# A change to a kernel

A Trainium2 kernel in raw Bass. Each change is traced through the code before it is run; then its result is given, and at the end why.

## The inputs

From the reference program:

~~~python
D_MODEL = 2048
BATCH = 1
SEQ = 256
DEPTH = 1
HEAD_DIM = 128
BRANCH_W = D_MODEL // 2
N_BRANCH = 3
NSA_HEADS = BRANCH_W // HEAD_DIM
NSA_KV_HEADS = NSA_HEADS // 4
NSA_GROUP = NSA_HEADS // NSA_KV_HEADS
CMP_BLOCK = 32
CMP_STRIDE = 16
SEL_BLOCK = 64
SEL_TOPK = 16
WINDOW = 512
Q_BLOCK = 128
SEL_QCHUNK = 16
SB_HEADS = BRANCH_W // HEAD_DIM
HG_DK = 128
HG_DV = 128
HG_HEADS = BRANCH_W // HG_DV
HG_CHUNK = 64
D_FF = 256 * ((8 * D_MODEL // 3 + 255) // 256)
CONV_W = 3
REL_BUCKETS = 32
REL_MAX_DIST = 128
EPS = 1e-6
NEG = -1e30
TINY = 1e-30
NSA_Q = NSA_HEADS * HEAD_DIM
NSA_KV = NSA_KV_HEADS * HEAD_DIM
NSA_GATE = 3 * NSA_HEADS
SB_W = SB_HEADS * HEAD_DIM
HG_KW = HG_HEADS * HG_DK
HG_VW = HG_HEADS * HG_DV
SPLIT_SIZES = (NSA_Q,) + (NSA_KV,) * 6 + (NSA_GATE,) + (SB_W,) * 3 + (HG_KW, HG_KW, HG_VW, HG_VW, N_BRANCH * D_MODEL)
IN_COLS = sum(SPLIT_SIZES)
N_HEADS = 4
BRANCH_WIDTH = N_HEADS * HEAD_DIM
N_BRANCHES = 4
DIFF_DIM = HEAD_DIM // 2
IDX_HEADS = 16
def setup_inputs(seed=0):
    out = dict(first_inputs(seed))
    for name, value in second_inputs(seed + 1).items():
        if name != "x":
            out[name + "_2"] = value
    return out
def setup_inputs(seed=0):
    import zlib
    import numpy as np
    out = dict(_drawn_inputs(seed))
    spreads = {}
    factors = {'norm_attn': 3.96,
     'nsa_q_gain': 8.0,
     'nsa_k_gain': 8.0,
     'cmp_pos': 8.0,
     'rel_bias': 7.347,
     'hg_norm_gain': 8.0,
     'norm_ffn': 4.158,
     'conv_b': 4.206,
     'diff_lq1_2': 64.0,
     'diff_lk1_2': 6.183,
     'diff_lq2_2': 42.048,
     'diff_lk2_2': 31.096,
     'diff_subln_w_2': 42.788,
     'norm_w_2': 3.713,
     'fox_b_f_2': 8.0}
    for name, (base, spread) in spreads.items():
        noise = np.random.default_rng([zlib.crc32(name.encode()), seed]).standard_normal(out[name].shape)
        drawn = base * np.exp(spread * noise) if base else spread * noise
        out[name] = jnp.asarray(drawn.astype(out[name].dtype))
    for name, factor in factors.items():
        out[name] = (out[name] * factor).astype(out[name].dtype)
    return out
~~~

## The kernel

This version passes the check below. Parts that the changes do not touch are left out, as marked.

~~~python
from contextlib import ExitStack
import math
import concourse.bass as bass
import numpy as np
from concourse import mybir
F32 = mybir.dt.float32
F32R = mybir.dt.float32r
I32 = mybir.dt.int32
ALU = mybir.AluOpType
ACT = mybir.ActivationFunctionType
AX = mybir.AxisListType.X
T = 256
P = 128
D = 2048
KT = D // P
HEADS = 8
KV = 2
# ... lines 18 to 31 left out
RING = 4
# ... lines 33 to 39 left out
BLK = BT * P
N_NSA = 21
N_SB = 24
N_SB1 = 8
N_HG = 32
N_CW = 4
WOVEN = (0, 1, 0, 0, 1, 0)
N_G = 16
N_Y = 8
N_O = 16
N_UP = 2 * FT
N_DN = FT
N_B = 57
N_Z = 16
N_Y2 = 4
# ... lines 55 to 58 left out
B_HG = B_SB2 + N_SB - N_SB1
B_G = B_HG + N_HG
B_G0 = B_G + 2 * N_G
B_Y = B_G0 + N_G
B_O = B_Y + 3 * N_Y
B_UP = B_O + N_O
B_DN = B_UP + N_UP
B_B = B_DN + N_DN
B_Z = B_B + N_B
B_G2 = B_Z + N_Z
# ... lines 69 to 76 stand in the diff
        if g <= n < g + 4:
            return g
    return None
def plain_end(n, end):
    return min([g for g in V_GROUPS if g > n] + [end])
def use(n):
    v = 2 * sum(n >= g + 4 for g in V_GROUPS)
    if n < B_WOVEN + len(WOVEN):
        return n - v - WOVEN[:max(0, n - B_WOVEN)].count(0)
    if n <= B_DN:
        return n - v - N_CW
    return n - v - N_CW - N_DN - max(0, min(n - B_Y2, 4 * N_Y2))
# ... lines 89 to 116 left out
BK = 66
def build(nc, wstream, xT_d, const_d, vec_d, tab_d, hot_d, out):
    bias_d = nc.dram_tensor("bias_scratch", (N_BROW, P, PITCH), F32, kind="Internal").ap()
# ... lines 120 to 126 stand in the diff
        o_raw = base
        o_hi = o_raw + RING * BLK * 4
        o_hh = o_hi + RING * BLK * 4
# ... lines 130 to 132 left out
        top = [o_small]
        def at(name, shape, offset, dt=F32):
            return nc.alloc_sbuf_tensor_at(name, shape, dt, offset=offset)
        def small(name, cols, dt=F32):
            t = at(name, [P, cols], top[0], dt)
            top[0] += (cols * 4 + 31) // 32 * 32
            return t
        raw = [at(f"raw{i}", [P, BLK], o_raw + i * BLK * 4) for i in range(RING)]
        whi = [at(f"whi{i}", [P, BLK], o_hi + i * BLK * 4, F32R) for i in range(RING)]
        wlo = [at(f"wlo{i}", [P, BLK], o_raw + i * BLK * 4, F32R) for i in range(RING)]
        HX = at("HX", [P, 2 * KT, T], o_hh, F32R)
        HH, HL = HX[:, 0:KT, :], HX[:, KT:2 * KT, :]
        XR = at("XR", [P, KT, T], o_hh)
        A = at("arena", [P, 92, T], o_ar)
        SCR = at("scratch", [P, KT * T], o_ar + 76 * TILE)
        XT = at("XT", [P, KT, T], o_ar + 76 * TILE)
        GL = at("GL", [P, KT * T], o_hl)
# ... lines 150 to 164 left out
        ACTX = at("ACTX", [P, 2, FT, T], o_ar, F32R)
        ACTH, ACTL = ACTX[:, 0, :, :], ACTX[:, 1, :, :]
        cbuf = at("cbuf", [P, 2, 2, T], o_ar + 88 * TILE)
        YH = at("YH", [P, 16, T], o_ar + 40 * TILE, F32R)
        YL = at("YL", [P, 16, T], o_ar + 58 * TILE, F32R)
# ... lines 170 to 177 left out
        cst = small("cst", N_CONST)
        vec = small("vec", N_VEC)
        negge = small("negge", P, F32R)
        ones_r = small("ones_r", P, F32R)
# ... lines 182 to 194 stand in the diff
        lsf = small("lsf", 5 * 8)
# ... lines 196 to 203 stand in the diff
            return cst[:, c:c + n]
        ones, ident = ones_r[:, :].bitcast(F32), C(C_ID)
        gps = [ctx.enter_context(nc.psum_tensor(f"gemm{i}", [P, 512], F32)) for i in range(2)]
        M = ctx.enter_context(nc.psum_tensor("mix", [P, 6, 512], F32))
# ... lines 208 to 211 left out
        def early_bank(r, j):
            if r == 0:
                return gps[j % 8][:, :] if j % 8 < 2 else M[:, (1, 2, 3, 4, 0, 5)[j % 8 - 2], :]
            return gps[(use((0, B_UP, B_B)[r]) + j) % 2][:, :] if j % 6 < 2 else M[:, j % 6 - 1, :]
        def y_banks(u):
# ... lines 217 to 222 stand in the diff
 sq_ready sq_sum acc_ready xg_ready xg_h xg_l f_taps hp_ready rstd_ready ss_ready ln_ready fin_out hh_ready h_ready
 fin_sq warm_zero hi_ready lo_ready hi_piece lo_piece x_high x_low gemm_done evac_done
 act_step dve_step g0_sig
 nsa_qk blk_f blk_h blk_l gelu_act gelu_dve
 cmp_ready cmp_mm v_half gexp gate_ready
 bias_in0 bias_in1
# ... lines 229 to 235 stand in the diff
 y_f y_h y_l out_done
 att_s att_logit att_max att_exp att_p att_pt att_ptc att_o att_out
 head_sq sum_hi head_ss head_rstd""".split()
# ... lines 239 to 244 stand in the diff
        raw_in = [ctx.enter_context(nc.semaphore(f"raw_in{i}")) for i in range(RING)]
        bias_in = [s["bias_in0"], s["bias_in1"]]
        class Step:
            def __init__(self, eng, sem):
                self.eng, self.sem, self.n, self.it, self.per = eng, sem, 0, 0, 0
            def mark(self, ins):
                ins.then_inc(self.sem, 1)
                self.n += 1
                return ins
            def hold(self):
                self.eng.wait_ge(self.sem, self.n + self.it * self.per)
# ... lines 256 to 258 left out
        def blocks(eng, n0, count, body, step=None, per=0):
            loops = count // RING
            if loops > 1:
                with eng.Fori(0, loops) as it:
                    if step:
                        step.it, step.per = it, per * RING
                        began = step.n
                    for j in range(RING):
                        body(it * RING + (n0 + j), (n0 + j) % RING, it + (n0 + j) // RING, it * RING + j, j)
                    if step:
                        assert step.n - began == per * RING, (step.n - began, per)
                if step:
                    step.it, step.per = 0, 0
                    step.n = began + per * RING * loops
                done = loops * RING
            else:
                done = 0
            for j in range(done, count):
                body(n0 + j, (n0 + j) % RING, (n0 + j) // RING, j, j)
# ... lines 278 to 292 left out
        def pick(view, i):
            if isinstance(i, int):
                return view[i]
            return view[bass.ds(i, 1), :, :].rearrange("o p t -> (o p) t")
# ... lines 297 to 337 left out
        MG2, tmp2 = tiles(16, 32), (tiles(32, 36), tiles(36, 40))
        block = ctx.enter_context(nc.Block())
        @block.sync
        def _(sp):
            def load(n, slot):
                g = group_of(n) if isinstance(n, int) else None
                if g is None:
                    sp.dma_start(raw[slot][:, :], pick(wstream, stream_index(n))).then_inc(raw_in[slot], 16)
                    return
                four, to = fourth(n - g), raw[slot][:, :].rearrange("p (c x) -> p c x", c=4)
                if g == B_V0:
                    sp.dma_start(to[:, 0:2, :], wstream[g - 2:g, :, four].rearrange("c p x -> p c x")).then_inc(v0_sem(slot), 16)
                    src, to = wstream[g + 2:g + 4, :, four].rearrange("c p x -> p c x"), to[:, 2:4, :]
                else:
                    src = wstream[g:g + 4, :, four].rearrange("c p x -> p c x")
                sp.dma_start(to, src).then_inc(raw_in[slot], 16)
            def reload(n, slot, turn, i, j):
                sp.wait_ge(s["gemm_done"], n + 1)
                load(n + RING, slot)
            def reloads(a, b):
                while a < b:
                    n = 4 if group_of(a + RING) else plain_end(a + RING, b + RING) - RING - a
# ... lines 360 to 371 stand in the diff
                sp.dma_start(raw[n][:, fourth(k)], wstream[n][:, fourth(k)]).then_inc(piece_sem(n, k), 16)
            load_x(0, 2, x_in[0])
            sp.dma_start(vec[:, 0:V_QG], vec_d[:, 0:V_QG]).then_inc(s["gains_in"], 16)
# ... lines 375 to 383 left out
            sp.dma_start(raw[3][:, 0:1024], wstream[3][:, 0:1024]).then_inc(half_in, 16)
            sp.dma_start(raw[3][:, 1024:2048], wstream[3][:, 1024:2048]).then_inc(raw_in[3], 16)
            blocks(sp, 0, RING, reload)
            sp.dma_start(vec[:, V_QG:], vec_d[:, V_QG:]).then_inc(s["const_in"], 16)
            sp.dma_start(cst[:, C_ID:], const_d[:, C_ID:]).then_inc(s["const_in"], 16)
            for n in range(RING, 3 * RING):
                reload(n, n % RING, n // RING, 0, 0)
            reloads(3 * RING, B_WOVEN - RING)
# ... lines 392 to 401 stand in the diff
                             ).then_inc(s["out_done"], 16)
            sp.wait_ge(s["out_done"], (len(OUT_AT) - 1) * 16)
        @block.gpsimd
        def _(pool):
# ... lines 406 to 418 left out
                pool.dma_start(btile[i % 2][:, 0:T], flat[:, 127:127 + T]).then_inc(bias_in[i % 2], 16)
                pool.dma_start(btile[i % 2][:, T:SEG], flat[:, 255:255 + P]).then_inc(bias_in[i % 2], 16)
# ... lines 421 to 428 stand in the diff
                return slice(4 * k, 4 * k + 4)
            for h in range(HEADS):
# ... lines 431 to 433 left out
            for r in range(4):
                pool.wait_ge(gate_out[r], 8 * 16)
# ... lines 436 to 438 left out
            for k in range(4):
                beside(B_Y + N_Y + k)
                if k == 0:
                    pool.wait_ge(s["evac_done"], use(B_Y + N_Y))
                gates_back(1, SCR[:, :], k)
            for k in range(4):
                beside(B_Y + 2 * N_Y + k)
                pool.dma_start(XT1[:, quarter(k), :], xT_d[:, quarter(k), :]).then_inc(s["x_back"], 16)
            for k in range(4):
                pool.wait_ge(s["evac_done"], use(B_O + 4 * k + 4))
                pool.dma_start(x1_d[:, quarter(k), :], XT1[:, quarter(k), :]).then_inc(s["x_saved"], 16)
            pool.wait_ge(s["x_saved"], 64)
            for k in range(4):
                beside(B_DN + k)
                pool.dma_start(XR[:, quarter(k), :], x1_d[:, quarter(k), :]).then_inc(s["x_back"], 16)
# ... lines 454 to 462 left out
            for k in range(3 * HEADS2):
# ... lines 464 to 466 left out
                elif k == 1:
                    pool.wait_ge(s["evac_done"], use(B_Z))
# ... lines 469 to 473 left out
            pool.wait_ge(s["y_f"], 4)
            for i in range(-7, 4 * N_Y2 - 2):
# ... lines 476 to 483 stand in the diff
                    pool.dma_start(XT2[:, quarter(k), :], x2_d[:, quarter(k), :]).then_inc(s["x2_back"], 16)
            pool.wait_ge(s["x2_back"], 64)
        @block.tensor
        def _(pe):
            def mm3(ps, w, mh, ml, slot, first, last, **kw):
                pe.matmul(ps, whi[slot][:, w], mh, start=first, stop=False, **kw)
                pe.matmul(ps, whi[slot][:, w], ml, start=False, stop=False, **kw)
                return pe.matmul(ps, wlo[slot][:, w], mh, start=False, stop=last, **kw)
            def mm2(bank, w, mh, mx, slot, first, last):
                def high():
                    return pe.matmul(bank.rearrange("p (c t) -> p c t", c=2), whi[slot][:, w], mx, start=first, stop=last)
                def low():
                    return pe.matmul(bank[:, 0:T], wlo[slot][:, w], mh, start=False, stop=False)
# ... lines 497 to 501 left out
            def cols(t):
                return slice(t * P, (t + 1) * P)
# ... lines 504 to 518 left out
            def project(n0, count, mh, ml, fresh=None):
                u0 = use(n0)
                def body(n, slot, turn, i, j):
                    pe.wait_ge(s["lo_ready"], n + 1)
                    u, bank = u0 + i, (u0 + j) % 2
                    if not (isinstance(u, int) and u < 2):
                        pe.wait_ge(s["evac_done"], u - 1)
                    for q in range(4 if fresh else 1):
                        ks = range(4 * q, 4 * q + 4) if fresh else range(KT)
                        if fresh:
                            pe.wait_ge(fresh[0], fresh[1] + q + 1)
                        ins = group(gps[bank][:, :], ks, KT, cols, mh, ml, slot)
                    ins.then_inc(s["gemm_done"], 1)
                blocks(pe, n0, count, body)
            def values(n, fresh=None):
                g, slot = group_of(n), n % RING
                b, u = n - g, use(g)
                wh = whi[slot][:, :].rearrange("p (c k f) -> p k c f", c=4, k=4)
                wl = wlo[slot][:, :].rearrange("p (c k f) -> p k c f", c=4, k=4)
# ... lines 538 to 547 stand in the diff
                        if t and B_HG < g < B_G:
                            if k == 0:
                                pe.wait_ge(s["xv"], b // 2 + 1)
                            xh, xl = XV[kk // 8][0][:, kk % 8, :], XV[kk // 8][1][:, kk % 8, :]
# ... lines 552 to 558 stand in the diff
                u0 = use(n0)
                def body(n, slot, turn, i, j):
                    pe.wait_ge(s["lo_ready"], n + 1)
                    pe.wait_ge(s["evac_done"], u0 + i - 1)
                    for c in range(2):
                        ins = group(y_banks(u0 + j)[:, c, :], range(8), 8, lambda k: cols(c * 8 + k), lambda k: x[:, k, :],
# ... lines 565 to 571 stand in the diff
                    pe.wait_ge(sem, count)
                    for b in range(2):
                        if k0 == 0:
                            pe.wait_ge(s["lo_ready"], n0 + b + 1)
                            pe.wait_ge(s["evac_done"], free or u0 + b - 1)
                        ins = group(gps[(u0 + b) % 2][:, :], range(k0, k1), KT, cols, mh, mx, (n0 + b) % RING)
                        if k1 == KT:
# ... lines 579 to 584 stand in the diff
            def xk(k):
                return HX[:, k::KT, :]
            def ux(r, k):
                return UX[r][:, k::U_STEP[r], :]
            at = [0]
            def advance(count, fresh=None):
                while count:
# ... lines 592 to 594 left out
                    else:
                        n = min(count, plain_end(at[0], N_BLOCKS) - at[0])
# ... lines 597 to 599 left out
            def norm_sums(r):
                bank = sums[r]
# ... lines 602 to 624 left out
            def turn(ps, src, n=P, p0=0):
                return pe.transpose(ps, src, ident[p0:p0 + n, p0:p0 + n])
# ... lines 627 to 820 left out
            def down(c, kk, k, slot, low, first=False, last=False):
                one = isinstance(k, int)
                if low:
                    mh = ACTH[:, k, :] if one else ACTH[:, bass.ds(k, 1), :].rearrange("p o t -> p (o t)")
                    return pe.matmul(down_bank(c)[:, 0:T], wlo[slot][:, cols(kk * 8 + c)], mh, start=False, stop=False)
                mx = ACTX[:, :, k, :] if one else ACTX[:, :, bass.ds(k, 1), :].rearrange("p a o t -> p a (o t)")
# ... lines 827 to 836 left out
            for half in range(2):
                n0 = B_DN + half * (N_DN // 2)
# ... lines 839 to 915 left out
            def scores(i):
                kind, h = i // HEADS2, i % HEADS2
# ... lines 918 to 926 left out
            for i in range(4 * HEADS2):
                kind, h = i // HEADS2, i % HEADS2
# ... lines 929 to 934 left out
                turn(M[:, 2, T:SEG], e[:, P:T]).then_inc(s["att_pt"], 1)
# ... lines 936 to 947 left out
                pt = SCR[:, 3072:3072 + SEG]
                v = A[:, b0 + 8 + h, :]
# ... lines 950 to 955 stand in the diff
                    pe.wait_ge(s["y_l"], 4 if i else 1)
# ... lines 957 to 969 stand in the diff
            n = N_BLOCKS - 1
            pe.wait_ge(s["lo_ready"], n + 1)
            for k in range(KT):
                ins = mm3(M[:, 0, 0:T], cols(k), HH[:, k, :], HL[:, k, :], n % RING, k == 0, k == KT - 1)
            ins.then_inc(s["gemm_done"], 1)
# ... lines 975 to 981 left out
        def _(act):
            me = Step(act, s["act_step"])
            f = act.activation
            def split(n, slot, turn):
                if isinstance(n, int) and group_of(n) == B_V0:
                    act.wait_ge(v0_sem(slot), 32)
                act.wait_ge(raw_in[slot], (turn + 1) * 16)
                f(whi[slot][:, :], raw[slot][:, :], ACT.Copy).then_inc(s["hi_ready"], 1)
# ... lines 990 to 994 left out
            def plain(n0, count, take=None):
                def body(n, slot, turn, i, j):
                    ahead(n, slot, turn)
                    if take:
                        take(n, (use(n0) + j) % 2, i, j, turn - (n0 + j) // RING)
                blocks(act, n0, count if n0 + count < N_BLOCKS else count - AHEAD, body)
                if n0 + count >= N_BLOCKS:
                    for j in range(count - AHEAD, count):
                        body(n0 + j, (n0 + j) % RING, (n0 + j) // RING, j, j)
            def to_scratch(began):
                def take(n, bank, i, j, it):
                    c = i + began
                    act.wait_ge(s["evac_done"], c + (use(B_G0) + 1))
                    d = SCR[:, c * T:(c + 1) * T] if isinstance(i, int) else SCR[:, bass.ds(c * T, T)]
                    f(d, d, ACT.Sigmoid).then_inc(s["g0_sig"], 1)
# ... lines 1010 to 1012 left out
            def advance(count):
                while count:
                    first, end, take = [x for x in stages if x[0] <= at[0] < x[1]][0]
# ... lines 1016 to 1210 left out
            f(tiles(36, 44), tiles(36, 44), ACT.Exp, scale=-0.5).then_inc(s["head_rstd"], 1)
            def operand(n):
                if n == 1:
                    act.wait_ge(s["o_l"], 1)
                if n == 2:
                    act.wait_ge(s["gemm_done"], B_Y + N_Y)
                o = (0, 20, 44)[n]
                f(OH[n % 2][:, :, :], A[:, o:o + 8, :], ACT.Copy).then_inc(s["o_h"], 1)
            def gate(n, g, chunks):
                for k in chunks:
                    act.wait_ge(gate_in[n % 3], 64 * (n // 3) + 16 * (k + 1))
                    f(g[:, k * 1024:(k + 1) * 1024], g[:, k * 1024:(k + 1) * 1024], ACT.Sigmoid).then_inc(s["g_sig"], 1)
# ... lines 1223 to 1228 stand in the diff
            advance(1)
            operand(1)
            advance(B_Y - at[0])
            def second(m):
                if 2 <= m < N_Y + 2:
                    act.wait_ge(s["evac_done"], use(B_Y) + m - 1)
                elif m >= N_Y + 2:
                    act.wait_ge(s["y_done"], m - N_Y - 1)
                u = use(B_Y + m)
                act.wait_ge(s["gemm_done"], B_Y + m + 1)
                f(tiles(68 + 2 * (u % 2), 70 + 2 * (u % 2)).rearrange("p (c t) -> p c t", c=2), y_banks(u)[:, :, T:2 * T], ACT.Copy
                  ).then_inc(s["y_second"], 1)
# ... lines 1241 to 1265 left out
            def conv(n, bank, i, j):
# ... lines 1267 to 1274 left out
                if j % 2:
                    pair = half(i, j)
# ... lines 1277 to 1280 left out
            def hi(pair, b):
                act.wait_ge(s["f_act"], pair + 1)
                dst = ACTH[:, pair, :] if isinstance(pair, int) else ACTH[:, bass.ds(pair, 1), :].rearrange("p o t -> p (o t)")
# ... lines 1284 to 1352 left out
            for i in range(4 * HEADS2):
# ... lines 1354 to 1372 left out
                if i == 3 * HEADS2:
                    y_high(3)
                    act.wait_ge(s["head_ss"], 4)
                    f(SCR[:, 0:1024], M[:, 4:6, :].rearrange("p a b -> p (a b)"), ACT.Sqrt,
                      bias=cst[:, C_EPS:C_EPS + 1], scale=1.0 / P).then_inc(s["head_rstd"], 1)
# ... lines 1378 to 1380 left out
            advance(B_Y2 - 2 - at[0])
            gate(2, SCR, (0, 1))
            advance(1)
            gate(2, SCR, (2, 3))
            advance(1)
            plain(B_Y2, N_Y2)
            for i in range(N_Y2, 4 * N_Y2):
                n, k = i // N_Y2, i % N_Y2
# ... lines 1389 to 1399 stand in the diff
                f(rstd[:, token_half(h)], M[:, 4 + h, 0:P], ACT.Sqrt, bias=cst[:, C_EPS:C_EPS + 1], scale=1.0 / D
                  ).then_inc(s["ln_ready"], 1)
        @block.vector
        def _(dve):
            me = Step(dve, s["dve_step"])
            tt, ts, stt = dve.tensor_tensor, dve.tensor_scalar, dve.scalar_tensor_tensor
            def split(n, slot, turn):
                dve.wait_ge(s["hi_ready"], n + 1)
                if isinstance(n, int) and n == N_NSA - 1:
                    w = whi[slot][:, :].rearrange("p (k c) -> p k c", c=P)
                    r = raw[slot][:, :].rearrange("p (k c) -> p k c", c=P)
                    tt(w[:, :, 32:56], r[:, :, 0:24], w[:, :, 0:24].bitcast(F32), ALU.subtract).then_inc(s["lo_ready"], 1)
                    return
                tt(wlo[slot][:, :], raw[slot][:, :], whi[slot][:, :].bitcast(F32), ALU.subtract).then_inc(s["lo_ready"], 1)
# ... lines 1414 to 1419 left out
            def plain(n0, count, u0=0, take=None, per=0):
                def body(n, slot, turn, i, j):
                    if take:
                        loop[0] = turn - (n0 + j) // RING
                        take(n, u0, i, j)
                    ahead(n, slot, turn)
                blocks(dve, n0, count if n0 + count < N_BLOCKS else count - AHEAD, body, me, per)
                if n0 + count >= N_BLOCKS:
                    for j in range(count - AHEAD, count):
                        body(n0 + j, (n0 + j) % RING, (n0 + j) // RING, j, j)
            at = [0]
            def join(dst, bank):
                return dve.tensor_reduce(dst, halves(bank), AX, ALU.add)
            def to_arena(dst0):
                def take(n, u0, i, j):
                    dve.wait_ge(s["gemm_done"], n + 1)
                    join(tile(i + dst0), gps[(u0 + j) % 2][:, :]).then_inc(s["evac_done"], 1)
                return take
            def woven(n, u0, i, j):
                k = n - B_WOVEN
                if WOVEN[k]:
                    dve.wait_ge(s["gemm_done"], n + 1)
                    join(tile(20 + N_SB1 - 1 + sum(WOVEN[:k])), gps[use(n) % 2][:, :]).then_inc(s["evac_done"], 1)
            def values(group, began):
                def take(n, u0, i, j):
                    if i + began < 3:
                        return
                    u, v = use(V_GROUPS[group]), V_ARENA[group]
                    for t in range(2):
                        if t == 0:
                            dve.wait_ge(s["v_half"], group + 1)
                        else:
                            dve.wait_ge(s["gemm_done"], n + 1)
                        bank, w = gps[(u + t) % 2], slice(t * P, t * P + P)
                        if group == 0:
                            d = A[:, v:v + 8, w].rearrange("p (a b) t -> p a b t", b=4)[:, :, 0:2, :]
                            src = bank[:, :].rearrange("p (a b t) -> p a b t", a=2, b=2)
                        else:
                            d, src = A[:, v:v + 4, w], bank[:, :].rearrange("p (b t) -> p b t", b=4)
                        dve.tensor_copy(d, src).then_inc(s["evac_done"], 1)
                return take
# ... lines 1461 to 1476 stand in the diff
                    dve.wait_ge(s["gemm_done"], n + 1)
                    c = i + began
                    if isinstance(i, int) and c >= 12:
                        dve.wait_ge(gate_out[c % 4], 2 * N_G // 4 * 16)
                    d = SCR[:, c * T:(c + 1) * T] if isinstance(i, int) else SCR[:, bass.ds(c * T, T)]
                    join(d, gps[(u0 + j) % 2][:, :]).then_inc(s["evac_done"], 1)
                return take
            def value_stage(group):
                return (V_GROUPS[group], V_GROUPS[group] + 4, lambda i: values(group, i))
            stages = (value_stage(0), (N_NSA - 1, B_SB, lambda i: to_gates),
# ... lines 1487 to 1498 stand in the diff
                    n = min(count, end - at[0])
                    plain(at[0], n, use(at[0]), take(at[0] - first))
# ... lines 1501 to 1510 left out
            def normed(r, k, sem):
                c = slice(4 * k, 4 * k + 4)
                if r == 0:
                    for i in range(4 * k, 4 * k + 4):
                        ins = stt(NM[0][:, i, :], XT[:, i, :], gain(0, i), rstd[:, :], ALU.mult, ALU.mult)
                    ins.then_inc(sem, 1)
                    return
                tt(NM[r][:, c, :], XG[r][:, c, :], rstd[:, :].unsqueeze(1).to_broadcast([P, 4, T]), ALU.mult).then_inc(sem, 1)
# ... lines 1519 to 1562 left out
            def no_squares():
                dve.memset(sqt[:, :], 0.0)
                me.mark(dve.memset(sqsum[:, :], 0.0))
# ... lines 1566 to 1630 left out
            for j in range(2):
                src = tiles(8 + 2 * j, 10 + 2 * j).rearrange("p (g t) -> p g t", g=KV)
                dst = blkF[:, j, :, 0:30].rearrange("p l (g n) -> p l g n", g=KV)
# ... lines 1634 to 1679 left out
            pair = [x.rearrange("p (g n) -> p g n", g=KV) for x in (kc[:, 0:30], gl[:, 64:94])]
# ... lines 1681 to 1801 left out
            def branch(first, mg, tmp, gate, began=0, sigs=0):
                def take(n, u0, i, j):
                    dve.wait_ge(s["y_second"], n + (1 - B_Y))
                    banks, y = y_banks(u0 + j), tmp[(u0 + j) % 2]
                    g, d = lookup(gate, (i + began) * 2, 512), lookup(mg, (i + began) * 2, 512)
                    y2 = y.rearrange("p (c t) -> p c t", c=2)
                    both = tt(y2, y2, banks[:, :, 0:T], ALU.add)
                    if first:
                        me.link(both)
                        tt(d, y, g, ALU.mult).then_inc(s["evac_done"], 1)
                    else:
                        both.then_inc(s["evac_done"], 1)
                        dve.wait_ge(s["evac_done"], u0 + i + 1)
                        dve.wait_ge(s["g_sig"], sigs + (began + i) // 2 + 1)
                        me.link(tt(y, y, g, ALU.mult))
                        tt(d, d, y, ALU.add).then_inc(s["y_done"], 1)
                return take
            def merged_low(done, mg, i, w):
                dve.wait_ge(s["mg_h"], done)
                tt(HL[:, w * i:w * i + w, :], A[:, mg + w * i:mg + w * i + w, :],
                   HH[:, w * i:w * i + w, :].bitcast(F32), ALU.subtract).then_inc(s["mg_l"], 1)
            def residual(r, x):
                def take(n, u0, i, j):
                    if r == 3 and isinstance(i, int) and i == KT - 1:
                        return
                    dve.wait_ge(s["gemm_done"], n + 1)
                    d = x[:, i, :] if isinstance(i, int) else x[:, bass.ds(i, 1), :].rearrange("p o t -> p (o t)")
                    bank = gps[(u0 + j) % 2]
                    me.link(tt(d, d, bank[:, T:2 * T], ALU.add))
                    tt(d, d, bank[:, 0:T], ALU.add).then_inc(s["evac_done"], 1)
                    dve.wait_ge(s["evac_done"], u0 + i + 1)
                    square_up(r, d, i)
# ... lines 1834 to 1860 left out
            take = residual(1, XT1)
# ... lines 1862 to 1895 left out
            u0 = u = use(B_UP)
            early(1, B_UP, lambda i: taps(u + i, i, i % 4, i // 2))
            began = me.n
# ... lines 1899 to 1902 left out
                    join(btile[j % 2][:, 0:T], gps[(u0 + j) % 2][:, :]).then_inc(s["evac_done"], 1)
# ... lines 1904 to 1909 left out
            def down_tile(half, c):
# ... lines 1911 to 1914 left out
                d, bank = XR[:, 8 * half + c, :], down_bank(c)
# ... lines 1916 to 2007 left out
            def stretch(i):
                kind = i // HEADS2
                n = 2 if kind == 2 else 1
                return kind, n, SCR[:, 2048:2048 + n * SEG]
            def logits(i):
                kind, n, E = stretch(i)
# ... lines 2014 to 2043 left out
            for i in range(4 * HEADS2):
                kind, n, E = stretch(i)
# ... lines 2046 to 2073 left out
                if i in (3 * HEADS2 + 1, 3 * HEADS2 + 2):
                    b = i - 3 * HEADS2 - 1
                    dve.wait_ge(s["head_rstd"], 4)
# ... lines 2077 to 2086 left out
            advance(B_Y2 - at[0])
            def gated(i):
                n, c = i // N_Y2, slice((i % N_Y2) * 1024, (i % N_Y2 + 1) * 1024)
                dve.wait_ge(s["g_sig"], 8 + i + 1)
                dve.wait_ge(s["gemm_done"], B_Y2 + i + 1)
                gate = (SCR, tiles(0, 16), GL, SCR)[n]
                y = M[:, 2 * (i % 2):2 * (i % 2) + 2, :].rearrange("p a b -> p (a b)")
                tt(tmp2[i % 2] if n else MG2[:, c], y, gate[:, c], ALU.mult).then_inc(s["y2_out"], 1)
                if n:
                    dve.wait_ge(s["y2_out"], i + 1)
                    tt(MG2[:, c], MG2[:, c], tmp2[i % 2], ALU.add).then_inc(s["y2_sum"], 1)
# ... lines 2098 to 2111 stand in the diff
            dve.wait_ge(s["acc_ready"], 3)
            for h in range(2):
# ... lines 2114 to 2161 left out
def kernel(**inputs):
# ... lines 2163 to 2200 left out
    def cols(at, v):
        v = v.reshape(-1, P).T
        vec[:, at:at + v.shape[1]] = v
# ... lines 2204 to 2224 left out
    ins = {"wstream": stream, "xT": np.ascontiguousarray(a["x"][0].reshape(T, KT, P).transpose(2, 1, 0)),
           "consts": const, "vecs": vec, "tables": tab, "onehot": hot}
# ... lines 2227 to 2232 left out
~~~

## The check

Each version is built for the chip and then run in the instruction-level simulator with its race detector on. The run must end, and the outputs must be finite and agree with the reference within bounds. A version can fail by a data race, a semaphore race, a deadlock, NaN or inf, wrong values, a read of memory that it has not written, or a refusal by the build. The simulator fills memory that was never written with NaN and refuses most reads of bytes that still belong to an earlier tile. The race detector takes semaphore waits and drains, with what follows from them, as order. Queue order serves between TensorE's matmuls and transposes, except in the row-tile case below; on another engine it does not order a compute instruction's write after an earlier compute instruction's read, whatever the distance. It also counts as data races, when nothing orders them, two engines on one PSUM bank and 32-partition quadrant, reads included; two matmuls from different row tiles of one tiling mode into one bank and quadrant; and two Pool instructions in which different Q7 cores both read or both write the same 16 partitions, the cores being counted from each operand's start partition. A wait on an engine's compute instruction covers its earlier compute instructions. Most reads of SBUF or PSUM bytes last written under another tensor's name are refused, padding included.

## Change 1, to the kernel above

~~~diff
--- before.py
+++ after.py
@@ -69,8 +69,11 @@
 B_Y2 = B_G2 + 4 * N_G
 B_O2 = B_Y2 + 4 * N_Y2
 N_BLOCKS = B_O2 + N_O
+B_SUMS2 = B_G2 + 44
 B_V0 = 16
 V_GROUPS = (B_V0, B_HG - 8, B_HG - 4, B_HG + 16, B_HG + 20) + tuple(B_B + 8 + 12 * i for i in range(HEADS2))
+N_VALUES = len(V_GROUPS)
+V_GROUPS += tuple(range(B_G2, B_Y2, 4))
 V_ARENA = (14, 36, 40, 60, 64, 8, 20, 32, 44)
 def group_of(n):
     for g in V_GROUPS:
@@ -120,7 +123,8 @@
     row_d = nc.dram_tensor("row_scratch", (N_BROW, SEG), F32, kind="Internal").ap()
     x1_d = nc.dram_tensor("x1_scratch", (P, KT, T), F32, kind="Internal").ap()
     x2_d = nc.dram_tensor("x2_scratch", (P, KT, T), F32, kind="Internal").ap()
-    gate_d = nc.dram_tensor("gate_scratch", (6 * N_G, P, T), F32, kind="Internal").ap()
+    gate_d = nc.dram_tensor("gate_scratch", (2 * N_G, P, T), F32, kind="Internal").ap()
+    gate2_d = nc.dram_tensor("gate2_scratch", (4, 4, 2, P, 512), F32, kind="Internal").ap()
     with ExitStack() as ctx:
         base = (nc.sbuf_base + 63) // 64 * 64
         TILE = T * 4
@@ -182,13 +186,14 @@
         tab = small("tab", N_BROW)
         btile = [small(f"btile{i}", SEG) for i in range(2)]
         rstd = small("rstd", T)
+        o_gates = top[0]
         gates = small("gates", T)
+        vc = small("vc", T)
         gate6 = small("gate6", HEADS * 6)
         gtmp = small("gtmp", 64)
         sc = small("sc", 32)
         st = small("st", 32)
         kc = small("kc", 32)
-        vc = small("vc", T)
         gl = small("gl", 64 * 5)
         fsig = [gates, vc]
         tm = small("tm", 2 * 32)
@@ -196,8 +201,8 @@
         sel = small("sel", 24)
         top8 = small("top8", 16)
         lam = small("lam", 16)
-        gring = [[SCR[:, 3072 + i * T:3072 + (i + 1) * T] for i in range(4)],
-                 [A[:, 56, :], A[:, 57, :], gates[:, :], vc[:, :]]]
+        gring = [SCR[:, 3072 + i * T:3072 + (i + 1) * T] for i in range(4)]
+        gring2 = [A[:, 56:58, :].rearrange("p a t -> p (a t)"), at("gates_vc", [P, 2 * T], o_gates)[:, :]]
         assert top[0] <= nc.sbuf_usable_end, (top[0], nc.sbuf_usable_end)
         sqsum, sqt = gates, vc
         def C(c, n=P):
@@ -217,6 +222,9 @@
             return M[:, 2 * (u % 2):2 * (u % 2) + 2, :]
         def down_bank(c):
             return gps[c][:, :] if c < 2 else M[:, c - 2, :]
+        def gate_bank(g, t):
+            k = (g - B_G2) // 4
+            return M[:, 4 + t, :] if k % 2 else gps[(use(g) + t) % 2][:, :]
         def halves(bank):
             return bank.rearrange("p (c t) -> p t c", c=2)
         names = """gains_in ones_in const_in tab_in bias_rows bias_evac row_out bias_out
@@ -229,7 +237,7 @@
  sb_q sb_z sb_lg sb_lm sb_r sb_a sb_am sb_o sb_out
  hg_ln hg_k hg_kq hg_kl hg_d xv hg_x0 hg_x1 hg_x2 hg_s hg_a hg_c hg_cc
  hg_o hg_ge hg_out
- o_h o_l y_second g_sig y_done y2_out y2_sum mg_h mg_l x_back x_saved
+ o_h o_l y_second g_sig y_done y2_out y2_sum mg_t mg_h mg_l x_back x_saved
  c_id f_exp f_act f_hi f_lo dn_tile xd_done x2_saved x2_back
  z_sig fox_mm tm_c fs_ln fs_ls fs_lb fs_bias
  ik_copied ix_s ix_r ix_acc lam_p lam_e
@@ -239,6 +247,7 @@
         s = {n: ctx.enter_context(nc.semaphore(n)) for n in names}
         x_in = [ctx.enter_context(nc.semaphore(f"x_in{i}")) for i in range(5)]
         gate_out = [ctx.enter_context(nc.semaphore(f"gate_out{i}")) for i in range(4)]
+        gate2_out = [ctx.enter_context(nc.semaphore(f"gate2_out{i}")) for i in range(2)]
         gate_in = [ctx.enter_context(nc.semaphore(f"gate_in{i}")) for i in range(3)]
         piece_in = [[ctx.enter_context(nc.semaphore(f"piece_in{n}{q}")) for q in range(3)] for n in range(3)]
         half_in = ctx.enter_context(nc.semaphore("half_in"))
@@ -360,12 +369,14 @@
                     n = min(n, b - a)
                     blocks(sp, a, n, reload)
                     a += n
-            def spill(layer, first, u0):
-                def body(n, slot, turn, i, j):
-                    reload(n, slot, turn, i, j)
-                    sp.wait_ge(s["evac_done"], i + (u0 + 1))
-                    sp.dma_start(pick(gate_d, i + first), gring[layer][j % 4]).then_inc(gate_out[j % 4], 16)
-                return body
+            def spill(n, slot, turn, i, j):
+                reload(n, slot, turn, i, j)
+                sp.wait_ge(s["evac_done"], i + (use(B_G) + 1))
+                sp.dma_start(pick(gate_d, i), gring[j % 4]).then_inc(gate_out[j % 4], 16)
+            def spill2(k):
+                for t in range(2):
+                    sp.wait_ge(s["evac_done"], use(B_G2 + 4 * k) + t + 1)
+                    sp.dma_start(gate2_d[k // 4, k % 4, t], gring2[t]).then_inc(gate2_out[t], 16)
             def load_x(a, b, sem):
                 sp.dma_start(XT[:, a:b, :], xT_d[:, a:b, :]).then_inc(sem, 16)
             def load_piece(n, k):
@@ -392,10 +403,13 @@
             for n in range(B_WOVEN - RING, B_WOVEN + len(WOVEN) + 1):
                 reload(n, n % RING, n // RING, 0, 0)
             reloads(B_WOVEN + len(WOVEN) + 1, B_G)
-            blocks(sp, B_G, 2 * N_G, spill(0, 0, use(B_G)))
+            blocks(sp, B_G, 2 * N_G, spill)
             reloads(B_G0, B_G2)
-            blocks(sp, B_G2, 4 * N_G, spill(1, 2 * N_G, use(B_G2)))
-            blocks(sp, B_Y2, N_BLOCKS - RING - B_Y2, reload)
+            for n in range(B_G2, B_Y2 + 1):
+                reload(n, n % RING, n // RING, 0, 0)
+                if n > B_G2 and (n - B_G2) % 4 == 0:
+                    spill2((n - B_G2) // 4 - 1)
+            blocks(sp, B_Y2 + 1, N_BLOCKS - RING - B_Y2 - 1, reload)
             for k, (a, b) in enumerate(zip(OUT_AT, OUT_AT[1:])):
                 sp.wait_ge(s["fin_out"], k + 1)
                 sp.dma_start(out[P * a:P * b, :].rearrange("(k p) t -> p k t", p=P), NM[3][:, a:b, :]
@@ -421,8 +435,12 @@
             def gates_back(n, dst, k):
                 if n >= 3 or k:
                     pool.wait_ge(gate_in[n % 3], 64 * (n // 3) + 16 * k)
-                pool.dma_start(dst[:, k * 1024:(k + 1) * 1024].rearrange("p (k t) -> p k t", t=T),
-                               gate_d[n * N_G + 4 * k:n * N_G + 4 * k + 4].rearrange("k p t -> p k t")).then_inc(gate_in[n % 3], 16)
+                to = dst[:, k * 1024:(k + 1) * 1024]
+                if n < 2:
+                    to, src = to.rearrange("p (k t) -> p k t", t=T), gate_d[n * N_G + 4 * k:n * N_G + 4 * k + 4].rearrange("k p t -> p k t")
+                else:
+                    to, src = to.rearrange("p (t x) -> p t x", t=2), gate2_d[n - 2, k].rearrange("t p x -> p t x")
+                pool.dma_start(to, src).then_inc(gate_in[n % 3], 16)
             def beside(n):
                 pool.wait_ge(s["gemm_done"], n)
             def quarter(k):
@@ -476,8 +494,8 @@
                 beside(B_Y2 + i)
                 n, k = (i + 7) // 4, (i + 7) % 4
                 if k == 0 and n < 4:
-                    for r in range(4):
-                        pool.wait_ge(gate_out[r], (8 + 4 * n + 4) * 16)
+                    for t in range(2):
+                        pool.wait_ge(gate2_out[t], (4 * n + 4) * 16)
                 if n < 4:
                     gates_back(2 + n, (SCR, tiles(0, 16), GL, SCR)[n], k)
                 elif n == 4:
@@ -538,10 +556,13 @@
                 pe.wait_ge(s["lo_ready"], n + 1)
                 if fresh:
                     pe.wait_ge(fresh[0], fresh[1] + b + 1)
+                gate = (g - B_G2) // 4
                 for t in range(2):
-                    if b == 0:
-                        pe.wait_ge(s["evac_done"], u + t - 1)
-                    bank = gps[(u + t) % 2][:, :].rearrange("p (c f) -> p c f", c=4)
+                    if b == 0 and gate != 1:
+                        pe.wait_ge(s["evac_done"], u + t - (1 if gate < 1 else 3))
+                    if b == 0 and g == B_SUMS2:
+                        pe.wait_ge(s["head_rstd"], 4)
+                    bank = (gps[(u + t) % 2][:, :] if gate < 0 else gate_bank(g, t)).rearrange("p (c f) -> p c f", c=4)
                     for k in range(4):
                         kk = 4 * b + k
                         xh, xl = HH[:, kk, cols(t)], HL[:, kk, cols(t)]
@@ -552,7 +573,7 @@
                         pe.matmul(bank, xh, wh[:, k], start=kk == 0, stop=False)
                         pe.matmul(bank, xl, wh[:, k], start=False, stop=False)
                         ins = pe.matmul(bank, xh, wl[:, k], start=False, stop=kk == KT - 1)
-                    if b == 3 and t == 0:
+                    if b == 3 and t == 0 and gate < 0:
                         ins.then_inc(s["v_half"], 1)
                 ins.then_inc(s["gemm_done"], 1)
             def branch(n0, x):
@@ -565,7 +586,7 @@
                                     lambda k: x[:, k::8, :], slot)
                     ins.then_inc(s["gemm_done"], 1)
                 blocks(pe, n0, N_Y, body)
-            def pair(n0, sem, marks, mh, mx, between=None, free=None):
+            def pair(n0, sem, marks, mh, mx, between=None, free=None, after={}):
                 u0, k0 = use(n0), 0
                 pe.wait_ge(s["evac_done"], free or u0 - 1)
                 for count, k1 in marks:
@@ -579,6 +600,8 @@
                             ins.then_inc(s["gemm_done"], 1)
                         if between and between[1] == k1 and b == 0:
                             norm_sums(between[0])
+                    if k1 in after:
+                        merged_turn(after[k1])
                     k0 = k1
             def hk(k):
                 return HH[:, k, :]
@@ -950,6 +973,15 @@
                 pe.matmul(M[:, 3, 0:T], v[:, 0:P], pt[:, 0:T], start=True, stop=False)
                 pe.matmul(M[:, 3, P:T], v[:, P:T], pt[:, T:SEG], start=False, stop=True).then_inc(s["att_o"], 1)
             advance(B_Y2 - at[0])
+            def merged_turn(q):
+                pe.wait_ge(s["y2_sum"], 2 * N_Y2 + q + 1)
+                if q:
+                    pe.wait_ge(s["mg_l"], N_Y + q)
+                for t in range(2):
+                    for c in range(4):
+                        o = q * 1024 + t * 512 + c * P
+                        ins = turn(M[:, 4 + c // 2, (c % 2) * T + t * P:(c % 2) * T + t * P + P], MG2[:, o:o + P])
+                ins.then_inc(s["mg_t"], 1)
             for i in range(4 * N_Y2):
                 n = B_Y2 + i
                 if i in (0, N_Y2):
@@ -957,13 +989,20 @@
                 pe.wait_ge(s["lo_ready"], n + 1)
                 if i >= 2:
                     pe.wait_ge(s["y2_out"], i - 1)
-                for c in range(4):
+                wh = whi[n % RING][:, :].rearrange("p (c k f) -> p k c f", c=4, k=4)
+                wl = wlo[n % RING][:, :].rearrange("p (c k f) -> p k c f", c=4, k=4)
+                for t in range(2):
+                    bank = M[:, 2 * (i % 2) + t, :].rearrange("p (c f) -> p c f", c=4)
                     for k in range(4):
                         kk = 4 * (i // N_Y2) + k
-                        ins = mm3(M[:, 2 * (i % 2) + c // 2, (c % 2) * T:(c % 2 + 1) * T], cols(c * 4 + k),
-                                  YH[:, kk, :], YL[:, kk, :], n % RING, k == 0, k == 3)
+                        yh, yl = YH[:, kk, cols(t)], YL[:, kk, cols(t)]
+                        pe.matmul(bank, yh, wh[:, k], start=k == 0, stop=False)
+                        pe.matmul(bank, yl, wh[:, k], start=False, stop=False)
+                        ins = pe.matmul(bank, yh, wl[:, k], start=False, stop=k == 3)
                 ins.then_inc(s["gemm_done"], 1)
-            pair(B_O2, s["mg_l"], [(N_Y + i + 1, 4 * i + 4) for i in range(N_Y2)], hk, xk)
+                if i > 3 * N_Y2:
+                    merged_turn(i - 3 * N_Y2 - 1)
+            pair(B_O2, s["mg_l"], [(N_Y + i + 1, 4 * i + 4) for i in range(N_Y2)], hk, xk, after={8: 3})
             project(B_O2 + 2, N_O - 3, hk, xk)
             def sum_half(h, squares, first):
                 return pe.matmul(M[:, 4 + h, 0:P], ones, squares[:, token_half(h)], start=first, stop=not first)
@@ -1223,6 +1262,10 @@
             def merged_high(sem, done, mg, i, w):
                 act.wait_ge(sem, done)
                 f(HH[:, w * i:w * i + w, :], A[:, mg + w * i:mg + w * i + w, :], ACT.Copy).then_inc(s["mg_h"], 1)
+            def turned_high(q):
+                act.wait_ge(s["mg_t"], q + 1)
+                f(HH[:, 4 * q:4 * q + 4, :].rearrange("p a t -> p (a t)"), M[:, 4:6, :].rearrange("p a b -> p (a b)"), ACT.Copy
+                  ).then_inc(s["mg_h"], 1)
             advance(1)
             act.wait_ge(s["hg_out"], 1)
             operand(0)
@@ -1389,11 +1432,13 @@
                 gate(2 + n, (tiles(0, 16), GL, SCR)[n - 1], (k,))
                 if i < 4 * N_Y2 - 1:
                     plain(B_Y2 + i, 1)
-                if n == 3 and k:
-                    merged_high(s["y2_sum"], 2 * N_Y2 + k, 16, k - 1, 4)
-            merged_high(s["y2_sum"], 3 * N_Y2, 16, N_Y2 - 1, 4)
+                if n == 3 and k > 1:
+                    turned_high(k - 2)
             plain(B_O2 - 1, 1)
-            plain(B_O2, N_O)
+            turned_high(2)
+            plain(B_O2, 1)
+            turned_high(3)
+            plain(B_O2 + 1, N_O - 1)
             act.preload_act_table_set("sqrt_and_others")
             for h in range(2):
                 act.wait_ge(s["ss_ready"], 4 + h)
@@ -1461,16 +1506,26 @@
             def to_gates(n, u0, i, j):
                 dve.wait_ge(s["gemm_done"], n + 1)
                 join(gates[0:56, :], gps[(u0 + j) % 2][0:56, :]).then_inc(s["evac_done"], 1)
-            def to_ring(layer, began):
+            def gate_values(k):
+                def take(n, u0, i, j):
+                    if n % 4 != (B_G2 + 3) % 4:
+                        return
+                    dve.wait_ge(s["gemm_done"], n + 1)
+                    for t in range(2):
+                        if k:
+                            dve.wait_ge(gate2_out[t], 16 * k)
+                        dve.tensor_copy(gring2[t], gate_bank(B_G2 + 4 * k, t)).then_inc(s["evac_done"], 1)
+                return take
+            def to_ring(began):
                 def take(n, u0, i, j):
                     dve.wait_ge(s["gemm_done"], n + 1)
                     r = (j + began) % 4
-                    turns = (j + began) // 4 + layer * 2 * N_G // 4
+                    turns = (j + began) // 4
                     if not isinstance(i, int):
                         dve.wait_ge(gate_out[r], (loop[0] + turns) * 16)
                     elif turns:
                         dve.wait_ge(gate_out[r], turns * 16)
-                    join(gring[layer][r], gps[(u0 + j) % 2][:, :]).then_inc(s["evac_done"], 1)
+                    join(gring[r], gps[(u0 + j) % 2][:, :]).then_inc(s["evac_done"], 1)
                 return take
             def to_scratch(began):
                 def take(n, u0, i, j):
@@ -1487,12 +1542,13 @@
                       (B_SB, B_WOVEN, lambda i: to_arena(20 + i)), (B_WOVEN, B_WOVEN + len(WOVEN), lambda i: woven),
                       (B_WOVEN + len(WOVEN), B_HG - 8, lambda i: to_arena(20 + N_SB1 - 1 + sum(WOVEN) + i)),
                       value_stage(1), value_stage(2), (B_HG, B_HG + 16, lambda i: to_arena(44 + i)),
-                      value_stage(3), value_stage(4), (B_HG + 24, B_G, lambda i: to_arena(68 + i)), (B_G, B_G0, lambda i: to_ring(0, i)),
+                      value_stage(3), value_stage(4), (B_HG + 24, B_G, lambda i: to_arena(68 + i)), (B_G, B_G0, to_ring),
                       (B_G0, B_Y, to_scratch),
                       value_stage(5), (B_B + 12, B_B + 20, lambda i: to_arena(12 + i)),
                       value_stage(6), (B_B + 24, B_B + 32, lambda i: to_arena(24 + i)),
                       value_stage(7), (B_B + 36, B_B + 44, lambda i: to_arena(36 + i)),
-                      value_stage(8), (B_B + 48, B_Z, lambda i: to_arena(48 + i)), (B_Z, B_G2, lambda i: to_arena(58 + i)), (B_G2, B_Y2, lambda i: to_ring(1, i)))
+                      value_stage(8), (B_B + 48, B_Z, lambda i: to_arena(48 + i)), (B_Z, B_G2, lambda i: to_arena(58 + i))) + tuple(
+                          (B_G2 + 4 * k, B_G2 + 4 * k + 4, lambda i, k=k: gate_values(k)) for k in range(4 * N_Y2))
             def advance(count):
                 while count:
                     first, end, take = [x for x in stages if x[0] <= at[0] < x[1]][0]
@@ -2098,14 +2154,19 @@
             for i in range(3 * N_Y2):
                 gated(i)
                 plain(B_Y2 + i, 1)
+            def turned_low(q):
+                dve.wait_ge(s["mg_h"], N_Y + q + 1)
+                tt(HL[:, 4 * q:4 * q + 4, :].rearrange("p a t -> p (a t)"), M[:, 4:6, :].rearrange("p a b -> p (a b)"),
+                   HH[:, 4 * q:4 * q + 4, :].rearrange("p a t -> p (a t)").bitcast(F32), ALU.subtract).then_inc(s["mg_l"], 1)
             for i in range(3 * N_Y2, 4 * N_Y2):
                 gated(i)
-                if i > 3 * N_Y2:
-                    merged_low(N_Y + i - 3 * N_Y2, 16, i - 3 * N_Y2 - 1, 4)
-                if i == 4 * N_Y2 - 1:
-                    merged_low(N_Y + N_Y2, 16, N_Y2 - 1, 4)
+                if i > 3 * N_Y2 + 1:
+                    turned_low(i - 3 * N_Y2 - 2)
                 plain(B_Y2 + i, 1)
+            turned_low(2)
+            turned_low(3)
             dve.wait_ge(s["x2_back"], 64)
+            no_squares()
             plain(B_O2, N_O, use(B_O2), residual(3, XT2), 3)
             d = XT2[:, KT - 1, :]
             dve.wait_ge(s["gemm_done"], N_BLOCKS)
~~~

### Trace

1. Hunks in order.
- Constants: `B_SUMS2 = B_G2 + 44`; `V_GROUPS` gains 16 groups of four over `B_G2..B_Y2`; this changes `use`, `group_of`, `plain_end`.
- DRAM: `gate_d` shrinks to 32 tiles; new `gate2_d` (4,4,2,P,512).
- SBUF: `vc` moves next to `gates`; alias `gates_vc` over both; `gring2` is two 512-column slots.
- `gate_bank`: even k in `gps`, odd k in M banks 4 and 5.
- Semaphores `mg_t`, `gate2_out[2]`.
- SP: `spill2(k)` replaces the layer-2 spill; unrolled reloads.
- Pool: `gates_back` reads `gate2_d` for n >= 2 and waits `gate2_out`.
- PE: `values` handles gates; Y2 matmuls give token-major output; `merged_turn` transposes; `pair` gets `after`.
- ACT: `turned_high`. DVE: `gate_values`, `turned_low`, `no_squares` before the last residual.

2. Counting. Does `use` agree with the evacuations? Each completed group subtracts 2, so `use(B_G2+4k) = use(B_G2)+2k`. `gate_values(k)` increments `evac_done` twice per k, 32 in all, and `use(B_O2)` is `use(B_G2)+32` since the Y2 blocks cancel. Agreed. `N_VALUES` is not used in any printed line.

3. Weight loads. `load` regroups only for int n. `reloads(B_G0, B_G2)` stops plain runs at `B_G2 - RING` through `plain_end`, then takes a run of 4, which `blocks` leaves unrolled (loops = 1). The new `for n in range(B_G2, B_Y2 + 1)` uses ints. So group B_G2 and all later ones are loaded as four quarters, viewed as (c k f), which `values` reads with `"p (c k f) -> p k c f"`. The last trip n = B_Y2 loads B_Y2+4, and the next `blocks` starts at B_Y2+1. Nothing is skipped.

4. PSUM reuse of gate banks. k=0 waits `u + t - 1`, the usual two-back rule on `gps`. For k>=2 the wait is `u + t - 3`, which is base+2k+t-3: bank t of group k-2 has count base+2(k-2)+t+1, the same number. k=2, t=0: base+1. k=15, t=1: base+28, group 13's second. Exact. k=1 takes M4, M5 without an evacuation wait; their former readers are in lines left out.

5. Head sums share M4 and M5. ACT reads `M[:, 4:6, :]` and raises `head_rstd` to 4; group k=11 (odd, g == `B_SUMS2`) waits `pe.wait_ge(s["head_rstd"], 4)` before writing. That closes reader against writer on that side. The other side, sums written after DVE has read group 9, rests on where the sums and the advances stand; both lie in omitted lines. If the sums wait on a later DVE increment, group 9's copy is covered. This remains open, as does whether the sums are issued before k=11.

6. Spill ring. DVE copies group k after `gate2_out[t] >= 16*k`, so spill k-1 of that slot has landed and no two spills share a `gate2_out` semaphore in flight; the Trainium skill's DMA page advises one semaphore per in-flight slot. SP issues spill2(k) after `reload(B_G2+4k+4)`. Could the loop lock? Spill2(0) needs gemm_done B_G2+5, the first block of group 1, which needs only evacuations before the gates. Group 2 needs group 0's copy, which needs no spill. DVE's copy 1 needs spill 0. SP has by then loaded through B_G2+8, the first block PE could reach. Middle k=7 is the same shifted by 28. Last: spill2(15) follows gemm_done B_Y2+1; the first Y2 block needs no gate. Pool's n=3 wait of 256 comes at i=5, after gemm_done B_Y2+5. No cycle.

7. Gate layout. Group k holds tokens t*128+p by 512 features; `gate2_d[k//4, k%4, t]`. Reload puts chunk k at (t x), 1024 columns. Y2 now writes `M[:, 2*(i%2)+t]` as (c f) with stationary `YH[:, kk, cols(t)]`; flattened that is t*512+c*128+f, the same as the gate chunk. Weight view c,k matches the removed `cols(c * 4 + k)`. `start=k == 0` clears each bank once. Outputs are 512 fp32, one bank.

8. Transposes back. `merged_turn(q)` sends `MG2[:, q*1024+t*512+c*128:+128]` to `M[:, 4+c//2, (c%2)*T+t*P]`: flat position c*256+t*128, so `HH[:, 4q+c, token]` is right. Eight transposes in two banks each overwrite their own columns; `first_mm` clears bits, not data, by the PSUM page of the Trainium skill. The MG2 data is complete at y2_sum 8+q+1, since increments start at i=4 and gated(12+q) is the (9+q)th.

9. Ordering of M4, M5 among three engines. PE q writes; ACT waits `mg_t` q+1; DVE waits `mg_h` N_Y+q+1; PE q+1 waits `mg_l` N_Y+q+1. No two touch the banks together. For q=0, DVE's copy of group 15 precedes the y2_sum PE waits on.

10. Tail deadlock. i=13: merged_turn(0) needs y2_sum 9 from gated(12). i=14: ACT turned_high(0); DVE gated(14), turned_low(0); PE turn(1) needs mg_l N_Y+1. i=15: ACT gates chunk 3 then turned_high(1); DVE gated(15), turned_low(1); PE turn(2). DVE then runs `plain(B_Y2+15, 1)` and turned_low(2), ACT `plain(B_O2-1, 1)` and turned_high(2). turn(3) sits inside `pair` after k1=8, which needs lo_ready B_O2+2, while turned_low(3) precedes DVE's plain(B_O2). So the split of B_O2+1 must come by plain(B_Y2+15): it does if `AHEAD` is at least 2. `AHEAD` stands in omitted lines; with the ring of four a depth of 2 or more is likely. Its load needs only gemm_done B_Y2+14.

11. The alias `gates_vc`. `gates` and `vc` are each 1024 bytes, so adjacent at `o_gates`; growth is zero. SP reads the name DVE wrote. Later reads under `gates`/`vc` would be refused, but `no_squares()` rewrites both `sqt` and `sqsum` fully. Is the memset ordered after SP's last read (spill 15)? SP's DMA raises gate2_out to 256, Pool waits, then gate_in, then ACT's `g_sig`, which gated(12) waits on. Closed. The memset is marked, and the residual's `me.link`, whose body is not printed, appears to wait that mark before `square_up`.

12. HH overwritten by turned_high(0): PE's last gate matmul precedes mg_t in queue order, and a wait covers earlier instructions. HL follows through mg_h. Operands are legal: `turned_low` has one PSUM input; `tensor_copy` reads PSUM to SBUF fp32.

13. Weighing. Indices, counts and bank hand-offs agree in all printed code. The open points include the head sums against group 9 and `AHEAD`, both in unseen lines, with the explicit `B_SUMS2` wait covering the visible half. The riskiest new access is PE's write of M4, M5 for group 11, closed by the `head_rstd` wait. The forecast is a pass; if it fails, a PSUM race or a deadlock near the head sums is likeliest.

Verdict before the run: it passes the check (chance of passing: 72 in 100).

### Result

The version passed the check. It also gave the right result on a Trainium2 chip.

## Why change 1 passed

A near version read memory that it had not written, or went out of bounds:

~~~text
RuntimeError: Attempt to read data for sbuf tensor gates_96 (id: 53) accessed memory that's potentially conflicting with
  - gates_vc_109 (line 139, 
~~~

From that version to this one:

~~~diff
--- before.py
+++ after.py
@@ -2167,4 +2167,5 @@
             turned_low(3)
             dve.wait_ge(s["x2_back"], 64)
+            no_squares()
             plain(B_O2, N_O, use(B_O2), residual(3, XT2), 3)
             d = XT2[:, KT - 1, :]
~~~

The change gives the bytes of `gates` and `vc` a second name: `at("gates_vc", [P, 2 * T], o_gates)`, slot 1 of `gring2`. For each gate group `gate_values` copies its second bank there. Later the residual adds up squares, and `sqsum, sqt = gates, vc` are those same bytes. The deciding rule is the check's: most reads of SBUF or PSUM bytes last written under another tensor's name are refused.

The line that keeps this right is `no_squares()` before `plain(B_O2, N_O, use(B_O2), residual(3, XT2), 3)`. Its memsets of `sqt[:, :]` and `sqsum[:, :]` cover both tensors fully, under their own names. The near version lacks only this call, and its message says that a read of `gates_96` met `gates_vc_109`. The reader is likely `square_up`; its body is not printed. The memset also puts the sum at zero where gate values stood.

Its order against SP's last read of the slot holds too. `spill2(15)` brings `gate2_out[1]` to 256, Pool waits for that before `gates_back` of the last gate, ACT waits `gate_in` before it raises `g_sig`, and `gated(12)` waits `g_sig` 21 on DVE, ahead of the memset.

The trace in hindsight. Step 11 decided it: it asked who rewrites `gates` and `vc` after the alias, answered with `no_squares()`, and followed the chain from SP's last read to the memset. The near version's message is the refusal that it foresaw. Step 13 instead ranked the M bank 4 and 5 write of group 11 as the riskiest access.

Step 5 left the head sums against group 9 to omitted lines, step 4 the earlier readers of those banks for k=1; step 10 guessed `AHEAD` to be at least 2, and step 11 guessed at `me.link`. The pass settles for the simulator that these cause no race or deadlock there; the correct chip run agrees.

To carry over. When a change lays a new tensor name over buffers that a later stage still reads under their old names, look for a full rewrite under each old name before that read, and check that it is ordered after the last read under the new name.
